# A change to a kernel

A Trainium2 kernel in raw Bass. Each change is traced through the code before it is run; then its result is given, and at the end why.

## The inputs

From the reference program:

~~~python
D_MODEL = 1024
BATCH = 1
SEQ = 1024
DEPTH = 1
PLE_DIM = 256
D_CONF = D_MODEL // 2
D_SC = D_MODEL // 2
N_GROUPS_CONF = 8
N_GROUPS_SC = 8
CONF_KERNEL = 31
SC_KERNEL = 3
FFN_KERNEL = 3
D_FF = 2816
EPS = 1e-6
W_IN_COLS = 2 * D_CONF + 3 * D_SC + 2 * D_MODEL
GRID_W = 64
CTX_LEN = 256
D_MIX = D_MODEL
D_ATTN = D_MIX // 2
D_POOL = D_MIX - D_ATTN
MLA_HEADS = 4
QK_NOPE_DIM = 128
QK_ROPE_DIM = 64
QK_HEAD_DIM = QK_NOPE_DIM + QK_ROPE_DIM
V_HEAD_DIM = D_ATTN // MLA_HEADS
Q_LORA_RANK = 256
KV_LORA_RANK = 128
ROPE_AXIS_DIM = QK_ROPE_DIM // 2
ROPE_BASE = 10000.0
POOL_WINDOWS = (2, 4, 8, 16)
POOL_GROUPS = len(POOL_WINDOWS)
POOL_GROUP_DIM = D_POOL // POOL_GROUPS
Q_BLOCK = 128
NORM_EPS = 1e-6
OFF_CQ = 0
OFF_CKV = OFF_CQ + Q_LORA_RANK
OFF_KR = OFF_CKV + KV_LORA_RANK
OFF_GA = OFF_KR + QK_ROPE_DIM
OFF_PIN = OFF_GA + D_ATTN
OFF_GP = OFF_PIN + D_POOL
D_IN_PROJ = OFF_GP + D_POOL
_drawn_inputs = setup_inputs
def setup_inputs(seed=0):
    out = dict(first_inputs(seed))
    for name, value in second_inputs(seed + 1).items():
        if name != "x":
            out[name + "_2"] = value
    return out
def setup_inputs(seed=0):
    import zlib
    import numpy as np
    out = dict(_drawn_inputs(seed))
    spreads = {}
    factors = {'b_gate': 8.0,
     'conv_a_b': 4.79,
     'ln_a_g': 3.21,
     'ln_a_b': 8.0,
     'conv_f_b': 6.214,
     'g_ple': 7.987,
     'ctx_2': 8.0,
     'c_ctx_2': 8.0,
     'b_mod_2': 5.488,
     'norm_g_2': 3.107,
     'q_lora_g_2': 8.0,
     'w_uq_2': 4.478,
     'kv_lora_g_2': 8.0,
     'q_norm_g_2': 8.0,
     'k_norm_g_2': 8.0,
     'pool_scale_2': 4.412}
    for name, (base, spread) in spreads.items():
        noise = np.random.default_rng([zlib.crc32(name.encode()), seed]).standard_normal(out[name].shape)
        drawn = base * np.exp(spread * noise) if base else spread * noise
        out[name] = __import__('jax').numpy.asarray(drawn.astype(out[name].dtype))
    for name, factor in factors.items():
        out[name] = (out[name] * factor).astype(out[name].dtype)
    return out
~~~

## The kernel

This version passes the check below. Parts that the changes do not touch are left out, as marked.

~~~python
import concourse.bass as bass
from concourse import mybir
from contextlib import ExitStack
F32 = mybir.dt.float32
F32R = mybir.dt.float32r
ALU = mybir.AluOpType
ACT = mybir.ActivationFunctionType
AX = mybir.AxisListType
P = 128
S = 1024
D = 1024
KD = D // P
H = 512
# ... lines 14 to 22 left out
CTX = 256
NKEY = S + CTX
KT = NKEY // P
HEADS, NOPE, ROPE, VD = 4, 128, 64, 128
QH = NOPE + ROPE
# ... lines 28 to 40 left out
COL = {}
# ... lines 42 to 129 left out
def build_program(nc, A, out, ydram, fdram, gdram, sdram):
    KB4 = 4096
    TB = 4160
    def at(name, shape, dtype, offset):
        return nc.alloc_sbuf_tensor_at(name, shape, dtype, offset=offset)
# ... lines 135 to 139 left out
    o_xbh = o_xal + 8 * KB4
# ... lines 141 to 144 left out
    o_t = o_c + 3648
# ... lines 146 to 152 left out
    XBh = at("xb_hi", [P, 8, S], F32R, o_xbh)
    XBl = at("xb_lo", [P, 8, S], F32R, o_xbl)
    R = at("resid", [P, 8, S], F32, o_r)
    ident = at("ident", [P, P], F32, o_c)
    ones = at("ones", [P, P], F32, o_c + 512)
    tab = at("tab", [P, 3 * P], F32, o_c + 1024)
    small = at("small", [P, 128], F32, o_c + 2560)
# ... lines 160 to 207 left out
    dgck = at("diag_ckv", [P, KT, P], F32, o_xah + 2 * KB4)
    CKh = at("ck_hi", [P, NKEY], F32R, o_r + 1024)
    CKl = at("ck_lo", [P, NKEY], F32R, o_r + 6144)
    CQh = at("cq_hi", [P, 2, S], F32R, o_r + 11264)
    CQl = at("cq_lo", [P, 2, S], F32R, o_r + 19456)
    krot = at("k_rot", [ROPE, NKEY], F32, o_r + 27648)
    ckvT = at("ckv_t", [P, NKEY], F32, o_t)
    krT = at("kr_t", [ROPE, NKEY], F32, o_t + 5120)
    sqkr = at("sq_kr", [ROPE, NKEY], F32, o_t + 10240)
    U3 = at("u3", [P, NKEY], F32, o_t + 15360)
# ... lines 218 to 220 left out
    inv = at("inv_cnt", [P, S], F32, o_t + 5120)
    pl = at("pooled", [P, S], F32, o_t)
    sgp = at("silu_gate_p", [P, S], F32, o_t + 9216)
    QNh = at("qn_hi", [P, S], F32R, o_xbh)
    QNl = at("qn_lo", [P, S], F32R, o_xbh + 4096)
    QRs = at("qr_hi_lo", [P, S], F32R, o_xbh + 8192)
    KNh = at("kn_hi", [P, NKEY], F32R, o_xbh + 12288)
    KNl = at("kn_lo", [P, NKEY], F32R, o_xbh + 17408)
    KRs = at("kr_hi_hi", [P, NKEY], F32R, o_xbh + 22528)
# ... lines 230 to 239 stand in the diff
    ybuf = at("y_back", [P, 8, S], F32, o_xbh)
    yout = at("out_t", [P, 2, S], F32, o_t)
    onat = at("out_nat", [P, 2, 8, P], F32, o_t + 2 * KB4)
    otr = at("out_token_raw", [P, 8, S], F32, o_r)
    otl = at("out_token_lo", [P, 8, S], F32R, o_r)
    oth = at("out_token_hi", [P, 8, S], F32R, o_xbl)
    oc = [at(f"out_copies_{k}", [P, 3, H], F32, o_ex + 3 * H * 4 * k) for k in range(2)]
    PS = nc.alloc_psum_tensor("ps", [P, 4096], F32)
    ST, SC, MODB = 2048, 3584, 3072
    conv_ps = PS[:, 6 * H:8 * H]
    sems = {}
    def sem(name):
        name = GOES_ON[name][0] if name in GOES_ON else name
        if name not in sems:
            sems[name] = nc.alloc_semaphore(name)
        return sems[name]
# ... lines 256 to 259 left out
    def f32(ap):
        return ap.bitcast(F32)
    def col(name, k, p=P):
# ... lines 263 to 366 left out
    def sync_program(sp):
# ... lines 368 to 378 left out
        L = Lin(SLABS["glu"])
# ... lines 380 to 382 left out
        sp.dma_start(gbc[:, :], A["g_mix"][0:1, :].to_broadcast([P, D])).then_inc(sem("consts_in"), 16)
# ... lines 384 to 560 left out
        L = Lin(SLABS["mla_in"])
# ... lines 562 to 566 left out
        L = Lin(SLABS["ga"])
# ... lines 568 to 574 left out
        L = Lin(SLABS["pin"])
# ... lines 576 to 584 left out
        def head_slab(h):
# ... lines 586 to 589 left out
            sp.dma_start(q2[:, :, 0:QH],
                         w_q[:, h * QH:(h + 1) * QH].rearrange("(k p) n -> p k n", p=P)).then_inc(sem(f"head_w{h % 2}"), 16)
# ... lines 592 to 606 left out
        L = Lin(SLABS["out"])
# ... lines 608 to 635 left out
    def pool_program(pool, n_slabs):
# ... lines 637 to 690 left out
        for begin, end, lag in ((SLABS["mix_b"] + 2, SLABS["ffn"] + 4, 0), (SLABS["ple"], SLABS["mla_in"], 0),
# ... lines 692 to 719 left out
            if begin == SLABS["out"] + 2:
# ... lines 721 to 727 left out
                for h in range(HEADS):
                    for t in range(8):
# ... lines 730 to 733 left out
                        if h == HEADS - 1 and t % 2 == 1:
                            j = 4 + t // 2
                            pool.wait_ge(sem("nope_pe"), 2 * HEADS)
# ... lines 737 to 750 left out
    def tensor_program(pe):
        mm = nc.tensor.matmul
        def split_products(dst, whk, wlk, rhk, rlk, first, last, begun=None):
# ... lines 754 to 763 left out
        def gemm(job, slab, rh, rl, kts, wcol, new_slab=True, n=1024, each_k=None, waited=KD, order=None,
                 col0=0, p=P, begins=1, weights=None, between=None, read=None):
            if job.n or job.c >= 2:
                pe.wait_ge(pair_free[job.slot], job.half())
            if new_slab:
                pe.wait_ge(split_done, slab.val(1))
            cuts = [(a, min(a + H, n)) for a in range(0, n, H)]
            order = order or range(kts)
            for n_k, k in enumerate(order):
                if between is not None:
                    between(n_k)
                if each_k is not None and k < waited:
                    pe.wait_ge(each_k[0], each_k[1] + (k + 1))
                if weights is None:
                    w = slice(wcol(k), wcol(k) + P)
                    wh, wl = whi[0:p, slab.slot, w], wlo[0:p, slab.slot, w]
                else:
                    wh, wl = (x[0:p, wcol(k)[0], wcol(k)[1]] for x in weights)
                last = split_products(
                    [pair(job, a, b) for a, b in cuts], wh, wl,
                    [rh[0:p, k, col0 + a:col0 + b] for a, b in cuts],
                    [rl[0:p, k, col0 + a:col0 + b] for a, b in cuts],
                    k == order[0], k == order[-1], begins if new_slab and k == order[0] else None)
                if read is not None and k == read[0]:
                    last.then_inc(read[1], 1)
            last.then_inc(job_done, 1)
        def warm(n, bank=6):
# ... lines 791 to 793 left out
        def w8(k):
# ... lines 795 to 953 left out
        for m in range(KD):
# ... lines 955 to 961 left out
            gemm(Lin(JOBS["wo"] + m), Lin(SLABS["wo"] + m), XAh, XAl, KD, w8, each_k=(sem("mx_lo"), 0) if m == 0 else None)
        def ffn_down(c, between=None):
# ... lines 964 to 969 left out
            for m in range(KD):
                if between is not None:
                    between(m)
                gemm(J + m, L + m // per, hi, lo, kts, lambda k: k * (P * per) + (m % per) * P, new_slab=m % per == 0,
                     between=first_lows if (c, m) == (1, 0) else None,
# ... lines 975 to 983 left out
        J, L = Lin(JOBS["ffn"]), Lin(SLABS["ffn"])
# ... lines 985 to 990 left out
        gemm(J, L, XBh, XBl, KD, w8, each_k=(sem("fx_lo"), 0), between=up_sums)
        gemm(J + 1, L + 1, XBh, XBl, KD, w8, between=up_scale)
        gemm(J + 2, L + 2, XBh, XBl, KD, w8)
        gemm(J + 3, L + 3, XBh, XBl, KD, w8, read=(3, sem("b12_read")))
# ... lines 995 to 1030 left out
        J, L = Lin(JOBS["down0"]), Lin(SLABS["down"])
# ... lines 1032 to 1052 left out
        J, L = Lin(JOBS["ple"]), Lin(SLABS["ple"])
        gemm(J, L, XBh, XBl, KD, w8, each_k=(sem("fx_lo"), 8), between=end_sums)
# ... lines 1055 to 1085 left out
        J, L = Lin(JOBS["mla_in"]), Lin(SLABS["mla_in"])
# ... lines 1087 to 1095 left out
        gemm(J, L, hch, hcl, KD, w8, n=CTX, begins=None, between=entry_steps)
        broadcast(Q1[:, :].rearrange("p (t n) -> p t n", n=P), 8, 4)
        gemm(J + 1, L + 1, hch, hcl, KD, w8, n=CTX, begins=None)
        def key_tile(u, k):
# ... lines 1100 to 1102 left out
            return split_products([pair(j, 0, H), pair(j, H, S)], whi[:, u, w], wlo[:, u, w],
                                  [XBh[:, k, 0:H], XBh[:, k, H:S]], [XBl[:, k, 0:H], XBl[:, k, H:S]],
# ... lines 1105 to 1111 left out
                key_tile(1, k - 1)
        key_tile(0, 7).then_inc(job_done, 1)
        for k in range(5, 8):
            last = key_tile(1, k)
        last.then_inc(job_done, 1)
# ... lines 1117 to 1127 stand in the diff
        def lora_scales(n):
            if n == 2:
                pe.wait_ge(sem("krot_mul"), 1)
                broadcast(dgck[:, :, :], KT, 6)
# ... lines 1132 to 1138 stand in the diff
        for a in (0, H):
            last = mm(PS[0:ROPE, ST + a:ST + a + H], rotm[:, :], krT[:, a:a + H], start=True, stop=True)
        last.then_inc(sem("rot_pe"), 1)
        gemm(j + 2, L + 2, XBh, XBl, KD, w8)
        gemm(j + 3, L + 3, XBh, XBl, KD, w8, between=lora_scales)
        J, L = Lin(JOBS["pin"]), Lin(SLABS["pin"])
        for gq in range(4):
            gemm(J + gq, L + gq, XBh, XBl, KD, w8, begins=3 if gq == 2 else 1)
        J, L = Lin(JOBS["pool"]), Lin(SLABS["pool"])
        for n, gq in enumerate(GROUPS):
            gemm(J + 2 * n, L + n, XBh, XBl, KD, w8)
            pe.wait_ge(sem("branch2_lo"), n + 1)
            gemm(J + (2 * n + 1), None, XAh[:, 4 + gq:5 + gq, :], XAl[:, 4 + gq:5 + gq, :], 1,
                 lambda k: (gq, slice(0, P)), new_slab=False, weights=(wpoolh, wpooll))
        def three(out, wh, wl, rh, rl, first=True, final=True):
            f = mm(out, wh, rh, start=first, stop=False)
            mm(out, wh, rl, start=False, stop=False)
            return f, mm(out, wl, rh, start=False, stop=final)
        def key_product(h, c):
            w = slice(0, NOPE)
            slot = Lin(SLABS["heads"] + h).slot
            k = slice(H * c, min(H * (c + 1), NKEY))
            first, last = three(PS[:, k], whi[:, slot, w], wlo[:, slot, w], CKh[:, k], CKl[:, k])
# ... lines 1162 to 1197 stand in the diff
            a, k0, k1 = PT_CHUNKS[j]
            pe.wait_ge(sem("p_scaled"), GOES_ON["p_scaled"][1] + 4 * g + 2 * a + (1 if k0 == 0 else 2))
            if 6 * g + j >= 2:
                pe.wait_ge(sem("pt_lo"), 6 * g + j - 1)
            for k in range(k0, k1):
                o = H * (5 + j % 2) + (k - k0) * P
                last = nc.tensor.transpose(PS[:, o:o + P], Pr[a][:, k * P:(k + 1) * P], ident[:, :])
            last.then_inc(sem("pt_pe"), 1)
        def scores(g, a, k0, k1, sums=None):
            q = slice(P * (2 * (g % 4) + a), P * (2 * (g % 4) + a + 1))
            o = PS[:, NKEY * a + k0:NKEY * a + k1]
            k = slice(k0, k1)
            mm(o, QNh[:, q], KNh[:, k], start=True, stop=False)
            if sums is not None:
                query_sum(sums)
            mm(o, QNh[:, q], KNl[:, k], start=False, stop=False)
            if sums is not None:
                query_sum(sums + 1)
            mm(o, QNl[:, q], KNh[:, k], start=False, stop=False)
            if sums is not None:
                query_sum(sums + 2)
# ... lines 1219 to 1222 left out
        def pv(g, at_col=SC):
            h = g // 4
            pe.wait_ge(sem("v_lo"), 5 * (h // 2 + 1))
            if g >= 1:
                pe.wait_ge(sem("o_read"), g)
            o = PS[:, at_col:at_col + 2 * P]
            v = slice(VD * (h % 2), VD * (h % 2 + 1))
            for k in range(KT):
                if k % 4 == 0:
                    pe.wait_ge(sem("pt_lo"), 6 * g + 4 + k // 4)
# ... lines 1233 to 1239 left out
        for h in range(HEADS):
# ... lines 1241 to 1243 left out
            if h:
                pe.wait_ge(sem("s_read"), 8 * h)
# ... lines 1246 to 1255 left out
            query_product(h, 0, NOPE, 3)
            if h:
                turn(before, 3)
            query_product(h, 1, NOPE, 3).then_inc(sem("rope_pe"), 1)
            if h:
                turn(before, 4)
                pe.wait_ge(sem("o_read"), before)
            for c in range(2):
                pe.wait_ge(sem("kn_sq"), GOES_ON["kn_sq"][1] + 3 * h + 1 + 2 * c)
# ... lines 1265 to 1276 stand in the diff
                wv = slice(5 * P, 7 * P)
# ... lines 1278 to 1283 stand in the diff
                        mm(o, CKh[:, keys], whi[:, L.slot, wv], start=True, stop=False)
                        mm(o, CKh[:, keys], wlo[:, L.slot, wv], start=False, stop=False)
                        last = mm(o, CKl[:, keys], whi[:, L.slot, wv], start=False, stop=True)
                    last.then_inc(sem("v_pe"), 1)
            g = 4 * h
            pe.wait_ge(sem("qr_f"), GOES_ON["qr_f"][1] + h + 1)
            pe.wait_ge(sem("qr_lo"), h + 1)
            pe.wait_ge(sem("kr_lo"), 2)
            pe.wait_ge(sem("kn_lo"), GOES_ON["kn_lo"][1] + 3 * h + 3)
            pe.wait_ge(sem("qn_lo"), GOES_ON["qn_lo"][1] + 2 * h + 2)
            if h % 2 == 0:
# ... lines 1295 to 1311 stand in the diff
            scores(g, 1, 768, 1280).then_inc(sem("s_done"), 1)
            for g in range(4 * h + 1, 4 * h + 4):
                pe.wait_ge(sem("s_read"), 2 * g - 1)
                scores(g, 0, 0, 512)
                if g > 4 * h + 1:
# ... lines 1317 to 1321 left out
                pe.wait_ge(sem("s_read"), 2 * g)
# ... lines 1323 to 1333 left out
        J, L = Lin(JOBS["out"]), Lin(SLABS["out"])
# ... lines 1335 to 1347 left out
        def out_product(q, k):
# ... lines 1349 to 1357 left out
            if (q, k) == (0, 1):
                pe.wait_ge(sem("pt_lo"), 6 * 4 * HEADS)
            if (q, k) == (0, 2):
                pe.wait_ge(sem("o_read"), 4 * HEADS)
# ... lines 1362 to 1378 left out
        pe.wait_ge(sem("s_read"), 8 * HEADS)
# ... lines 1380 to 1413 left out
    var, sd, rcp = small[:, 0:16], small[:, 16:32], small[:, 32:48]
    ssq, c_ss = small[:, 48:56], small[:, 56:58]
    Gx, Gc, gfn = small[:, 64:72], small[:, 72:80], small[:, 80:88]
    rql, rqs = small[:, 88:96], small[:, 96:104]
    eps_col = small[:, 64:65]
# ... lines 1419 to 1425 stand in the diff
            act.wait_ge(sem("var"), count)
            fn(sd[:, 0:n], var[:, 0:n], ACT.Sqrt).then_inc(sem("sd"), 1)
        act.dma_start(ident[:, :], A["ident"]).then_inc(sem("consts_in"), 16)
        act.dma_start(rotm[:, :], A["rotate"]).then_inc(sem("consts_in"), 16)
        act.wait_ge(sem("consts_set"), 2)
        fn(sd[:, 12:13], ones[:, 0:1], ACT.Sqrt)
        def x_square(t):
            act.wait_ge(*((sem("load_in0"), 16), (sem("load_in1"), 16), (sem("xn_in2"), 16), (sem("load_in0"), 32), (sem("load_in1"), 32))[t if t < 2 else t // 2 + 1])
            fn(sqj[t % 2][:, :], xn[:, t, :], ACT.Square, accum_out=ssq[:, t:t + 1]).then_inc(sem("n1_sq"), 1)
        def x_root(t):
            act.wait_ge(sem("row_var"), t + 1)
            fn(sd[:, t:t + 1], var[:, t:t + 1], ACT.Sqrt).then_inc(sem("row_sd"), 1)
# ... lines 1438 to 1455 left out
        for b, bin_ in enumerate(ROWS):
            r = 0
            for name, n in bin_:
                src = A[name]
                if name in ("q_norm_g_2", "k_norm_g_2"):
                    act.dma_start(rows[r:r + 1, b, :], src[0:1, 0:P]).then_inc(sem("rows_in"), 16)
                    act.dma_start(rows[r + 1:r + 2, b, 0:ROPE], src[0:1, P:QH]).then_inc(sem("rows_in"), 16)
# ... lines 1463 to 1476 left out
        def token_hi2(n, k0, c0, subs):
            act.wait_ge(sem("tok_dve"), subs)
            fn(XBh[:, k0:k0 + 4, c0:c0 + H], hraw[:, k0:k0 + 4, c0:c0 + H], ACT.Copy).then_inc(sem("tok_hi"), 1)
# ... lines 1480 to 1503 left out
        def win_activations(p):
# ... lines 1505 to 1508 left out
            elif kind == "cv":
                act.wait_ge(sem("pair_dve"), pair_dve(p))
                fn(T[2 + t % 2][:, 0:S], T[1][:, 0:S], ACT.Copy, scale=col("conv_b_w", t)).then_inc(sem("pair_act"), 1)
            elif kind == "gate":
                bias = [tab[:, COL["b_gate"] + t + j:COL["b_gate"] + t + j + 1] for j in range(2)]
                fn(pd[p % 2][:, 0:H], win_bank(p, 4), ACT.Sigmoid, bias=bias[1]).then_inc(sem("pair_act"), 1)
                act.wait_ge(sem("win_add"), 3 * p + 2)
                fn(pd[p % 2][:, H:S], pd[p % 2][:, H:S], ACT.Sigmoid, bias=bias[1]).then_inc(sem("pair_act"), 1)
                act.wait_ge(sem("win_add"), 3 * p + 3)
                fn(pc[p % 2][:, 0:S], pc[p % 2][:, 0:S], ACT.Sigmoid, bias=bias[0]).then_inc(sem("pair_act"), 1)
        def short_hi(c):
            k0, c0 = S_PLACE[c]
            act.wait_ge(sem("win_done"), WIN_AT[NWP - 1, (6, 5)[c]] + 1)
            fn(XBh[:, k0:k0 + 4, c0:c0 + H], gpad[:, :, H * c:H * (c + 1)], ACT.Copy).then_inc(sem("tok_hi"), 1)
# ... lines 1523 to 1571 left out
        for i in range(4):
# ... lines 1573 to 1575 left out
            fn(T[2 + i % 2][:, 0:S], conv[:, i, :], ACT.Square).then_inc(sem("ln_sq"), 1)
# ... lines 1577 to 1579 left out
        for i in range(4):
            act.wait_ge(sem("ln_n"), i + 1)
            fn(conv[:, i, :], conv[:, i, :], ACT.Silu, scale=col("ln_a_g", i), bias=col("ln_a_b", i)).then_inc(sem("a_silu"), 1)
            act.wait_ge(sem("a_silu"), i + 1)
            act.wait_ge(sem("win_done"), WIN_PRODUCTS)
            for c in range(2):
                k0, c0 = A_PLACE[c]
                fn(XBh[:, k0 + i, c0:c0 + H], conv[:, i, H * c:H * (c + 1)], ACT.Copy).then_inc(sem("branch_hi"), 1)
# ... lines 1588 to 1593 left out
        with act.Fori(0, KD // 2) as q:
            for u in range(2):
# ... lines 1596 to 1601 left out
                fn(tile(XBh, m), tile(R, m), ACT.Copy, scale=dcol("g_ffn", m)).then_inc(sem("fx_hi"), 1)
                settle(act)
                act.wait_ge(sem("ss_done"), q * 2 + (u + 1))
                fn(T[3][:, 0:S], tile(R, m), ACT.Square).then_inc(sem("fx_sq"), 1)
        def token_combs(ks):
            act.wait_ge(job_done, JOBS["ffn"])
            for k in ks:
                for to, u in ((2, 0), (1, 1)) if k < 4 else ((3, 0), (0, 1)):
                    fn(tcf[:, to, k % 4, :], R[:, k, H * u:H * (u + 1)], ACT.Copy, scale=col("g_ffn", k)).then_inc(sem("tc_act"), 1)
# ... lines 1611 to 1645 left out
        def comb_out(q, u, final=False):
# ... lines 1647 to 1662 left out
            fn(T[1][:, 0:S], T[0][:, 0:S], ACT.Identity, scale=dcol("conv_f_w", t), bias=dcol("conv_f_b", t)).then_inc(sem("fc_tap"), 1)
# ... lines 1664 to 1672 left out
        for c in range(NDC):
            if c >= 2:
                f_hi(c, range(4))
            if c == 0:
                for t in range(2):
# ... lines 1678 to 1682 left out
                    fn(rbc[:, :], cstage[:, t, :], ACT.Square, accum_out=c_ss[:, t:t + 1]).then_inc(sem("c_sq"), 1)
                act.wait_ge(sem("row_var"), 9)
                fn(sd[:, 8:10], var[:, 8:10], ACT.Sqrt).then_inc(sem("row_sd"), 1)
# ... lines 1686 to 1694 left out
        for m in range(KD):
            act.wait_ge(*free(Lin(JOBS["ffn_end"] + m)))
            fn(XBh[:, m, :], R[:, m, :], ACT.Copy, scale=col("g_ple", m)).then_inc(sem("fx_hi"), 1)
# ... lines 1698 to 1701 left out
            fn(T[1 + 2 * (m % 2)][:, 0:S] if m else rbc[:, :], R[:, m, :], ACT.Square).then_inc(sem("fx_sq"), 1)
# ... lines 1703 to 1709 left out
        for m in range(8):
            fn(ctxT[:, m, :], ctxT[:, m, :], ACT.Identity, scale=Gc[:, m:m + 1], bias=mod_sb[:, m, 1:2]).then_inc(sem("hc_f"), 1)
# ... lines 1712 to 1714 left out
        with act.Fori(0, KD - 1) as m:
# ... lines 1716 to 1720 left out
            fn(Q1[:, :], tile(R, m), ACT.Square).then_inc(sem("q12"), 1)
            fn(Q2[:, :], tile(R, m), ACT.Square, scale=dcol("g_final", m)).then_inc(sem("q12"), 1)
        for c in range(2):
# ... lines 1724 to 1729 left out
            fn(Q2[:, q], R[:, KD - 1, q], ACT.Square, scale=col("g_final", KD - 1)).then_inc(sem("q12"), 1)
        fn(T[1][ROPE:P, H + P:H + P + 1], ones[ROPE:P, 0:1], ACT.Sqrt)
        J = Lin(JOBS["mla_in"])
        def keys_out(j, a, b):
            act.wait_ge(job_done, j.val(1))
            fn(sqck[:, a:b], pair(j, 0, b - a), ACT.Square).then_inc(sem("lora_sq"), 1)
            fn(ckvT[:, a:b], pair(j, 0, b - a), ACT.Copy).then_inc(*one(free(j)))
        def rope_out(j, a, b):
            act.wait_ge(job_done, j.val(1))
            fn(sqkr[:, a:b], pair(j, 0, b - a, ROPE), ACT.Square).then_inc(sem("lora_sq"), 1)
            fn(krT[:, a:b], pair(j, 0, b - a, ROPE), ACT.Copy, scale=col("k_norm_g_2", 1, ROPE)).then_inc(*one(free(j)))
        root(16, 4)
        keys_out(J, S, NKEY)
        for m in range(8):
            if m == 2:
                rope_out(J + 1, S, NKEY)
            act.wait_ge(sem("h_n"), m + 1)
            fn(XBh[:, m, :], hT[:, m, :], ACT.Identity, bias=mod_sb[:, m, 0:1]).then_inc(sem("h_hi"), 1)
        keys_out(J + 2, 0, S)
        rope_out(J + 3, 0, S)
        for k in range(2):
            j = J + (4 + k)
# ... lines 1752 to 1757 stand in the diff
            fn(CQh[:, k, :], cqT[:, k, :], ACT.Copy, scale=col("q_lora_g_2", k)).then_inc(sem("cq_hi"), 1)
        for i in range(4):
            j = Lin(JOBS["ga"] + i)
            act.wait_ge(job_done, j.val(1))
            fn(ga[:, i, :], pair(j), ACT.Silu).then_inc(*one(free(j)))
            if i == 0:
                root(KT, 5)
# ... lines 1765 to 1776 left out
        for n, gq in enumerate(GROUPS):
# ... lines 1778 to 1783 left out
            act.dma_start(inv[:, :], A["inv_cnt"][gq:gq + 1, :].to_broadcast([P, S])).then_inc(sem("inv_in"), 16)
# ... lines 1785 to 1794 left out
        for v in range(2):
            fn(KRs[ROPE * v:ROPE * (v + 1), :], krot[:, :], ACT.Copy).then_inc(sem("kr_hi"), 1)
        def turned_hi(g, j):
            a, k0, k1 = ((0, 0, 4), (0, 4, 8), (0, 8, 10), (1, 0, 4), (1, 4, 8), (1, 8, 10))[j]
# ... lines 1799 to 1802 left out
            fn(PTh[:, k0:k1, P * a:P * (a + 1)], PS[:, o:o + (k1 - k0) * P].rearrange("p (t n) -> p t n", n=P),
               ACT.Copy).then_inc(sem("pt_hi_"), 1)
        def exponentials(g, a):
            t = 2 * (g % 4) + a
            act.wait_ge(sem("nbias"), 2 * g + a + 1)
            fn(Pr[a][:, :], Pr[a][:, :], ACT.Exp, scale=rqs[:, t:t + 1], bias=nbias[:, a:a + 1],
               accum_out=rsum4[:, t % 4:t % 4 + 1]).then_inc(sem("p_exp"), 1)
        for h in range(HEADS):
            before = 4 * h - 1
            for c in range(3):
                if h:
                    turned_hi(before, c)
                k = slice(H * c, min(H * (c + 1), NKEY))
                act.wait_ge(sem("kn_pe"), GOES_ON["kn_pe"][1] + 3 * h + c + 1)
                fn(KNh[:, k], PS[:, k], ACT.Copy, scale=col("k_norm_g_2", 0)).then_inc(sem("kn_hi"), 1)
# ... lines 1818 to 1824 stand in the diff
            fn(qwork[ROPE:P, :], PS[0:ROPE, 3 * H:5 * H], ACT.Square).then_inc(sem("qr_sq"), 1)
            if h:
                turned_hi(before, 4)
            act.wait_ge(sem("nope_pe"), 2 * h + 1)
            fn(QNh[:, 0:H], PS[:, 0:H], ACT.Copy, scale=col("q_norm_g_2", 0)).then_inc(sem("qn_hi"), 1)
            if h:
                turned_hi(before, 5)
            else:
                act.wait_ge(sem("kr_lo"), 1)
                fn(KRl[ROPE:P, :], f32(KRl[0:ROPE, :]), ACT.Copy).then_inc(sem("kr_lo"), 1)
                pool_high(7)
            act.wait_ge(sem("qn_lo"), GOES_ON["qn_lo"][1] + 2 * h + 1)
            fn(sqk[:, 0:H], PS[:, 0:H], ACT.Square).then_inc(sem("qn_sq"), 1)
            act.wait_ge(sem("nope_pe"), 2 * h + 2)
# ... lines 1839 to 1859 stand in the diff
                g = 4 * h + p
                if p:
                    for j in range(5):
                        turned_hi(g - 1, j)
# ... lines 1864 to 1869 left out
        act.wait_ge(sem("o_read"), 4 * HEADS)
# ... lines 1871 to 1925 left out
    def vector_program(dve):
        tt, ts, stt = nc.vector.tensor_tensor, nc.vector.tensor_scalar, nc.vector.scalar_tensor_tensor
        marks = [0]
        steps = [0]
        def link(ins):
            steps[0] += 1
            ins.then_inc(sem("chain"), 1)
            dve.wait_ge(sem("chain"), steps[0])
        def after_all(s, k):
            marks[0] += 1
            c = 58 + marks[0] % 6
            nc.vector.memset(small[:, c:c + 1], 0.0).then_inc(s, k)
        def rstd(n, width, cols, count, roots, dg=None, dcount=None, at_col=0, to=None, src=None):
            dve.wait_ge(sem("cols_pe"), cols)
            ts(var[:, 0:n], PS[:, SC + at_col:SC + at_col + n] if src is None else src, 1.0 / width, EPS, ALU.mult, ALU.add).then_inc(sem("var"), 1)
            dve.wait_ge(sem("sd"), count)
# ... lines 1942 to 1949 left out
        nc.vector.memset(ones[:, :], 1.0).then_inc(sem("consts_set"), 1)
# ... lines 1951 to 1953 left out
        def x_rcp(t):
            dve.wait_ge(sem("row_sd"), t + 1)
            nc.vector.reciprocal(rcp[:, t:t + 1], sd[:, t:t + 1]).then_inc(sem("chain"), 1)
# ... lines 1957 to 1960 left out
        for t in range(9):
            if t < 8:
# ... lines 1963 to 1965 left out
                stt(xs[:, t % 2, :], xn[:, t, :], rcp[:, t:t + 1], gbc[:, :], ALU.mult, ALU.mult).then_inc(sem("xs_ready"), 1)
# ... lines 1967 to 1979 left out
        def taps_of(a, b):
            for n in range(a, b):
# ... lines 1982 to 1987 left out
                if k == 0:
                    ts(conv_ps, source, col("conv_a_w", i), col("conv_a_b", i), ALU.mult, ALU.add).then_inc(sem("conv_tap"), 1)
# ... lines 1990 to 1992 left out
        def read_mod(g):
            dve.wait_ge(sem("mod_pe"), g + 1)
            n = 2 if g < 4 else 1
            bias = tab[:, COL["b_mod_2"] + 4 * g:COL["b_mod_2"] + 4 * g + 4]
            tt(mod_sb[:, 4 * g:4 * g + 4, 0:n], PS[:, SC + 64:SC + 72].rearrange("p (t n) -> p t n", n=2)[:, :, 0:n],
               bias.unsqueeze(2).to_broadcast([P, 4, n]), ALU.add).then_inc(sem("mod_read"), 1)
# ... lines 1999 to 2077 left out
        nc.vector.tensor_copy(tab[:, :], PS[:, SC:SC + 3 * P]).then_inc(sem("tab_ready"), 1)
# ... lines 2079 to 2183 left out
        def residual_tail(m, hi, lo, sq, gname, mval, sbase):
            dve.wait_ge(sem(hi), mval)
            stt(tile(XBl, m), tile(R, m), dcol(gname, m), f32(tile(XBh, m)), ALU.mult, ALU.subtract).then_inc(sem(lo), 1)
# ... lines 2187 to 2337 left out
        for c in range(NDC - 1):
            if c == 1:
# ... lines 2340 to 2343 left out
                for t in range(2):
                    ts(cstage[:, t, :], cstage[:, t, :], rcp[:, 8 + t:9 + t], None, ALU.mult).then_inc(sem("cs_ready"), 1)
# ... lines 2346 to 2362 left out
        for m in range(KD + 1):
# ... lines 2364 to 2367 left out
            def low(k):
                dve.wait_ge(sem("fx_hi"), 9 + k)
                stt(XBl[:, k, :], R[:, k, :], col("g_ple", k), f32(XBh[:, k, :]), ALU.mult, ALU.subtract).then_inc(sem("fx_lo"), 1)
# ... lines 2371 to 2434 left out
        link(nc.vector.tensor_copy(tot, PS[:, SC:SC + 16].rearrange("p (s t) -> p s t", s=2)))
        ts(var[:, 0:8], tot[:, 0, :], 1.0 / D, EPS, ALU.mult, ALU.add).then_inc(sem("chain"), 1)
        steps[0] += 1
        link(ts(tot[:, 1, :], tot[:, 1, :], 1.0 / D, EPS * EPS, ALU.mult, ALU.add))
        stt(var[:, 8:16], tot[:, 0, :], EPS / D, tot[:, 1, :], ALU.mult, ALU.add).then_inc(sem("var"), 1)
        dve.wait_ge(sem("sd"), 4)
        link(nc.vector.reciprocal(rcp[:, 0:16], sd[:, 0:16]))
        diagonals(Q1[:, :].rearrange("p (t n) -> p t n", n=P), 8, rh)
        dve.wait_ge(sem("bc_pe"), 4)
        for m in range(9):
            if m < 8:
                stt(hT[:, m, :], R[:, m, :], Gx[:, m:m + 1], PS[:, ST:ST + S], ALU.mult, ALU.mult).then_inc(sem("h_n"), 1)
            if m >= 1:
                dve.wait_ge(sem("h_hi"), m)
                dve.wait_ge(sem("h_n"), m)
                stt(XBl[:, m - 1, :], hT[:, m - 1, :], mod_sb[:, m - 1, 0:1], f32(XBh[:, m - 1, :]),
                    ALU.add, ALU.subtract).then_inc(sem("h_lo"), 1)
        diagonals(Q2[:, :].rearrange("p (t n) -> p t n", n=P), 8, rf)
        dve.wait_ge(sem("lora_sq"), 6)
        tt(cqs[:, 0, :], cqs[:, 0, :], cqs[:, 1, :], ALU.add).then_inc(sem("s12_done"), 1)
        dve.wait_ge(sem("bc_pe"), 5)
# ... lines 2456 to 2462 stand in the diff
        for k in range(2):
            dve.wait_ge(sem("cq_hi"), k + 1)
            stt(CQl[:, k, :], cqT[:, k, :], col("q_lora_g_2", k), f32(CQh[:, k, :]), ALU.mult, ALU.subtract).then_inc(sem("cq_lo"), 1)
        dve.wait_ge(*free(J + 3))
        dve.wait_ge(sem("rope_in"), 32)
        dve.wait_ge(sem("rot_pe"), 1)
        tt(U3[0:ROPE, 0:S], PS[0:ROPE, ST:ST + S], sinb[:, :], ALU.mult).then_inc(sem("krot_mul"), 1)
        tt(krot[:, 0:S], krT[:, 0:S], cosb[:, :], ALU.mult).then_inc(sem("krot_done"), 1)
        nc.vector.tensor_copy(krot[:, S:NKEY], krT[:, S:NKEY]).then_inc(sem("krot_done"), 1)
        dve.wait_ge(sem("krot_mul"), 1)
        dve.wait_ge(sem("krot_done"), 2)
        tt(krot[:, 0:S], krot[:, 0:S], U3[0:ROPE, 0:S], ALU.add).then_inc(sem("krot_done"), 1)
        dve.wait_ge(sem("bc_pe"), 6)
        stt(ckvT[:, :], ckvT[:, :], col("kv_lora_g_2", 0), PS[:, ST:ST + NKEY], ALU.mult, ALU.mult).then_inc(sem("ck_f"), 1)
# ... lines 2477 to 2482 left out
        for at_n, gq in enumerate(GROUPS):
# ... lines 2484 to 2510 left out
        for at_n, gq in enumerate(GROUPS):
# ... lines 2512 to 2515 left out
            stt(pl[:, :], pair(J + 1), col("pool_scale_2", gq), sgp[:, :], ALU.mult, ALU.mult).then_inc(sem("pool_ready"), 1)
# ... lines 2517 to 2519 left out
        nc.vector.memset(eps_col, EPS).then_inc(sem("chain"), 1)
        steps[0] += 1
        def turned_lo(g, j):
            a, k0, k1 = ((0, 0, 4), (0, 4, 8), (0, 8, 10), (1, 0, 4), (1, 4, 8), (1, 8, 10))[j]
# ... lines 2524 to 2526 left out
            tt(PTl[:, k0:k1, cols], PS[:, o:o + (k1 - k0) * P].rearrange("p (t n) -> p t n", n=P),
               f32(PTh[:, k0:k1, cols]), ALU.subtract).then_inc(sem("pt_lo"), 1)
        def maxima(g, a):
# ... lines 2530 to 2533 left out
            nc.vector.tensor_tensor_reduce(out=Pr[a][:, :], in0=PS[:, NKEY * a:NKEY * (a + 1)], in1=rkbc[:, :], scale=1.0,
                                           scalar=-3.0e38, op0=ALU.mult, op1=ALU.max,
                                           accum_out=mx[:, a:a + 1]).then_inc(sem("s_read"), 1)
            dve.wait_ge(sem("s_read"), 2 * g + a + 1)
            stt(nbias[:, a:a + 1], mx[:, a:a + 1], -1.0, rqs[:, t:t + 1], ALU.mult, ALU.mult).then_inc(sem("nbias"), 1)
        def inverse(g, a):
            t = 2 * (g % 4) + a
            dve.wait_ge(sem("p_exp"), 2 * g + a + 1)
            nc.vector.reciprocal(rsum4[:, t % 4:t % 4 + 1], rsum4[:, t % 4:t % 4 + 1]).then_inc(sem("rs"), 1)
        def gated(g):
# ... lines 2544 to 2547 left out
            tt(part, PS[:, o:o + 2 * P].rearrange("p (t q) -> p t q", t=2), part, ALU.mult).then_inc(sem("o_read"), 1)
        for h in range(HEADS):
            before = 4 * h - 1
            def key_lo(c):
                k = slice(H * c, min(H * (c + 1), NKEY))
                dve.wait_ge(sem("kn_hi"), GOES_ON["kn_hi"][1] + 3 * h + c + 1)
                stt(KNl[:, k], PS[:, k], col("k_norm_g_2", 0), f32(KNh[:, k]), ALU.mult, ALU.subtract).then_inc(sem("kn_lo"), 1)
            def query_fold(c):
                q = slice(H * c, H * (c + 1))
                dve.wait_ge(sem("qn_sq"), 2 * h + c + 1)
                tt(sqk[ROPE:P, q], sqk[ROPE:P, q], qwork[ROPE:P, q], ALU.add).then_inc(sem("q_fold"), 1)
            def query_lo(c):
                q = slice(H * c, H * (c + 1))
                dve.wait_ge(sem("qn_hi"), 2 * h + c + 1)
                stt(QNl[:, q], PS[:, q], col("q_norm_g_2", 0), f32(QNh[:, q]), ALU.mult, ALU.subtract).then_inc(sem("qn_lo"), 1)
# ... lines 2563 to 2573 left out
            if h == 0:
                dve.wait_ge(sem("rope_in"), 48)
                link(ts(csq[:, :], csq[:, :], col("q_norm_g_2", 1), None, ALU.mult))
                dve.wait_ge(sem("kr_hi"), 2)
                tt(KRl[0:ROPE, :], krot[:, :], f32(KRs[0:ROPE, :]), ALU.subtract).then_inc(sem("kr_lo"), 1)
            dve.wait_ge(sem("qr_sq"), GOES_ON["qr_sq"][1] + h + 1)
            tt(qwork[0:ROPE, :], PS[ROPE:P, 3 * H:5 * H], csq[ROPE:P, :], ALU.mult).then_inc(sem("chain"), 1)
            if h:
                turned_lo(before, 4)
            tt(PS[0:ROPE, 3 * H:5 * H], PS[0:ROPE, 3 * H:5 * H], csq[0:ROPE, :], ALU.mult).then_inc(sem("chain"), 1)
            steps[0] += 2
            query_lo(0)
            dve.wait_ge(sem("chain"), steps[0])
            tt(qwork[0:ROPE, :], PS[0:ROPE, 3 * H:5 * H], qwork[0:ROPE, :], ALU.add).then_inc(sem("qr_f"), 1)
            if h:
# ... lines 2589 to 2602 stand in the diff
                for i in range(KT // 2):
                    dve.wait_ge(sem("v_hi"), 5 * (h // 2) + i + 1)
                    tt(Vl[:, 2 * i:2 * i + 2, :], PS[:, H * (2 + i):H * (3 + i)].rearrange("p (t n) -> p t n", t=2),
                       f32(Vh[:, 2 * i:2 * i + 2, :]), ALU.subtract).then_inc(sem("v_lo"), 1)
            query_fold(1)
            dve.wait_ge(sem("qsum_pe"), h + 1)
            tt(tmp8, PS[:, SC + 272:SC + 280], rql, ALU.mult).then_inc(sem("qf"), 1)
            dve.wait_ge(sem("qf"), h * 4 + 1)
            tt(tmp8, tmp8, rql, ALU.mult).then_inc(sem("qf"), 1)
            dve.wait_ge(sem("qf"), h * 4 + 2)
            ts(var[:, 0:8], tmp8, 1.0 / QH, EPS, ALU.mult, ALU.add).then_inc(sem("head_var"), 1)
            dve.wait_ge(sem("head_sd"), h + 1)
            nc.vector.reciprocal(tmp8, sd[:, 0:8]).then_inc(sem("qf"), 1)
# ... lines 2616 to 2622 stand in the diff
                    inverse(g - 1, 1)
                    for j in range(3):
                        turned_lo(g - 1, j)
                maxima(g, 0)
                if p:
# ... lines 2628 to 2684 left out
        dve.wait_ge(sem("o_read"), 4 * HEADS)
# ... lines 2686 to 2777 left out
~~~

## The check

Each version is built for the chip and then run in the instruction-level simulator with its race detector on. The run must end, and the outputs must be finite and agree with the reference within bounds. A version can fail by a data race, a semaphore race, a deadlock, NaN or inf, wrong values, a read of memory that it has not written, or a refusal by the build. The simulator fills memory that was never written with NaN and refuses most reads of bytes that still belong to an earlier tile.

## Change 1, to the kernel above

~~~diff
--- before.py
+++ after.py
@@ -230,10 +230,12 @@
     KRl = at("kr_lo_lo", [P, NKEY], F32R, o_xbh + 27648)
     Vh = at("v_hi", [P, KT, 2 * VD], F32R, o_xbh + 32768)
     Vl = at("v_lo", [P, KT, 2 * VD], F32R, o_xbh + 43008)
-    sqk = at("sq_head", [P, NKEY], F32, o_xbh + 53248)
+    sqk = at("sq_head", [P, S], F32, o_xbh + 53248)
     qwork = at("q_rope_work", [P, S], F32, o_xbh + 58368)
     csq = at("cos_sin_q", [P, S], F32, o_xbh + 62464)
     PTh = at("pt_hi", [P, KT, 2 * P], F32R, o_xah)
+    KSQ = at("k_rope_squares", [P, NKEY], F32R, o_t + 20480)
+    onesr = at("ones_r", [P, P], F32R, o_t + 25600)
     rkbc = at("k_scale_bc", [P, NKEY], F32, o_xah + KT * 2 * P * 4)
     PTl = at("pt_lo", [P, KT, 2 * P], F32R, o_t)
     Pr = [at(f"prob{k}", [P, NKEY], F32, o_t + KT * 2 * P * 4 + 5120 * k) for k in range(2)]
@@ -1117,11 +1119,6 @@
         gemm(J + 4, L + 2, XBh, XBl, KD, w8)
         broadcast(Q2[:, :].rearrange("p (t n) -> p t n", n=P), 8, 5)
         gemm(J + 5, L + 3, XBh, XBl, KD, w8)
-        def key_sums(n):
-            if n == 4:
-                pe.wait_ge(sem("lora_sq"), 4)
-                for t in range(KT):
-                    mm(PS[:, SC + 32 + t:SC + 33 + t], sqkr[:, t * P:(t + 1) * P], ones[0:ROPE, 0:1], start=True, stop=True)
         def lora_sums(n):
             if n == 2:
                 column_sums(sqck, KT, 0, sem("lora_sq"), 3)
@@ -1132,7 +1129,7 @@
             if n == 5:
                 column_sums(cqs[:, 0, :], 8, 16, sem("s12_done"), 23)
         j, L = Lin(JOBS["ga"]), Lin(SLABS["ga"])
-        gemm(j, L, XBh, XBl, KD, w8, between=key_sums)
+        gemm(j, L, XBh, XBl, KD, w8)
         gemm(j + 1, L + 1, XBh, XBl, KD, w8, between=lora_sums)
         pe.wait_ge(*free(J + 3))
         pe.wait_ge(sem("y_ready"), 8)
@@ -1162,36 +1159,30 @@
             if c == 0:
                 first.then_inc(slab_begun, 1)
             return last
-        def key_sum(t):
-            return mm(PS[:, SC + 256 + t:SC + 257 + t], sqk[:, t * P:(t + 1) * P], ones[:, 0:1], start=True, stop=True)
+        def key_sums(h):
+            if h == 0:
+                pe.wait_ge(sem("ksq_ready"), 2)
+            else:
+                pe.wait_ge(sem("pt_lo"), 6 * 4 * h)
+            for a in range(0, NKEY, H):
+                b = min(a + H, NKEY)
+                o = PS[:, 5 * H + a:5 * H + b]
+                mm(o, onesr[:, :], KSQ[:, a:b], start=True, stop=False)
+                last = mm(o, ones[:, :], rkbc[:, a:b], start=False, stop=True)
+            last.then_inc(sem("ksum_pe"), 1)
         def query_sum(t):
             last = mm(PS[:, SC + 272 + t:SC + 273 + t], sqk[:, t * P:(t + 1) * P], ones[:, 0:1], start=True, stop=True)
             if t == 7:
                 last.then_inc(sem("qsum_pe"), 1)
-        def key_scales(h, j):
-            k0, k1 = ((0, 4), (4, 8), (8, 10))[j]
-            if j == 2:
-                pe.wait_ge(sem("kbc_read"), 3 * h + 1)
-            for k in range(k0, k1):
-                o = H * (5 + j % 2) + (k - k0) * P
-                last = mm(PS[:, o:o + P], rcp[:, k:k + 1].to_broadcast([P, P]), ident[:, :], start=True, stop=True)
-            last.then_inc(sem("kbc"), 1)
-        def query_product(h, c, col, at_bank, sums=None):
+        def query_product(h, c, col, at_bank):
             slot = Lin(SLABS["heads"] + h).slot
             q = slice(H * c, H * (c + 1))
             for k in range(2):
                 w = slice(NOPE + 2 * P * k + col, NOPE + 2 * P * k + col + P)
                 o = PS[:, H * (at_bank + c):H * (at_bank + c + 1)]
                 mm(o, whi[:, slot, w], CQh[:, k, q], start=k == 0, stop=False)
-                if sums is not None:
-                    key_sum(sums + 2 * k)
                 mm(o, whi[:, slot, w], CQl[:, k, q], start=False, stop=False)
-                if sums is not None:
-                    key_sum(sums + 2 * k + 1)
                 last = mm(o, wlo[:, slot, w], CQh[:, k, q], start=False, stop=k == 1)
-            if sums == 4:
-                key_sum(8)
-                key_sum(9).then_inc(sem("ksum_pe"), 1)
             return last
         PT_CHUNKS = ((0, 0, 4), (0, 4, 8), (0, 8, 10), (1, 0, 4), (1, 4, 8), (1, 8, 10))
         def turn(g, j):
@@ -1265,12 +1256,13 @@
                 pe.wait_ge(sem("kn_lo"), GOES_ON["kn_lo"][1] + 3 * h + 1 + c)
                 if c == 1 and h:
                     turn(before, 5)
-                query_product(h, c, 0, 0, 4 * c).then_inc(sem("nope_pe"), 1)
+                query_product(h, c, 0, 0).then_inc(sem("nope_pe"), 1)
             if h:
                 pe.wait_ge(sem("qr_f"), GOES_ON["qr_f"][1] + h + 1)
                 pv(before, 4 * H)
             if h == 0:
                 warm(2)
+            key_sums(h)
             if h % 2 == 0:
                 pe.wait_ge(sem("kn_lo"), GOES_ON["kn_lo"][1] + 3 * h + 3)
                 pe.wait_ge(sem("qr_f"), GOES_ON["qr_f"][1] + h + 1)
@@ -1278,6 +1270,8 @@
                 for i in range(KT // 2):
                     if i == 2 and h:
                         pe.wait_ge(sem("o_read"), 4 * h)
+                    if i == 3:
+                        pe.wait_ge(sem("k_log"), h + 1)
                     for k in (2 * i, 2 * i + 1):
                         keys = slice(k * P, (k + 1) * P)
                         o = PS[:, H * (2 + i) + 2 * P * (k % 2):H * (2 + i) + 2 * P * (k % 2 + 1)]
@@ -1295,17 +1289,8 @@
                 pe.wait_ge(sem("v_lo"), 5 * (h // 2) + 3)
             scores(g, 0, 1024, 1280)
             scores(g, 1, 0, 256)
-            pe.wait_ge(sem("k_rcp"), h + 1)
-            if h % 2 == 0:
-                pe.wait_ge(sem("v_lo"), 5 * (h // 2 + 1))
-            if h:
-                pe.wait_ge(sem("pt_lo"), 6 * g)
-                pe.wait_ge(sem("o_read"), g)
-            key_scales(h, 0)
             pe.wait_ge(sem("q_fold"), GOES_ON["q_fold"][1] + 2 * h + 1)
             scores(g, 0, 0, 512, 0)
-            key_scales(h, 1)
-            key_scales(h, 2)
             pe.wait_ge(sem("q_fold"), GOES_ON["q_fold"][1] + 2 * h + 2)
             scores(g, 0, 512, 1024, 4).then_inc(sem("s_done"), 1)
             scores(g, 1, 256, 768)
@@ -1419,7 +1404,7 @@
     mx, nbias = small[:, 104:106], small[:, 108:110]
     tmp8, tmp8b = small[:, 110:118], small[:, 118:126]
     tot = small[:, 110:126].rearrange("p (s t) -> p s t", s=2)
-    rsum4, krc, kvar, ksd = small[:, 10:14], small[:, 48:58], small[:, 66:76], small[:, 76:86]
+    rsum4 = small[:, 10:14]
     def scalar_program(act):
         fn = nc.scalar.activation
         def root(n, count):
@@ -1752,6 +1737,8 @@
             act.wait_ge(job_done, j.val(1))
             fn(cqs[:, k, :], pair(j), ACT.Square).then_inc(sem("lora_sq"), 1)
             fn(cqT[:, k, :], pair(j), ACT.Copy).then_inc(*one(free(j)))
+        act.wait_ge(sem("lora_sq"), 4)
+        fn(KSQ[0:ROPE, :], sqkr[:, :], ACT.Copy).then_inc(sem("ksq_hi"), 1)
         act.wait_ge(sem("y_out"), GOES_ON["y_out"][1] + 8 * 16)
         for k in range(2):
             act.wait_ge(*free(J + (4 + k)))
@@ -1818,7 +1805,7 @@
             for c in range(3):
                 k = slice(H * c, min(H * (c + 1), NKEY))
                 act.wait_ge(sem("kn_lo"), GOES_ON["kn_lo"][1] + 3 * h + c + 1)
-                fn(sqk[:, k], PS[:, k], ACT.Square).then_inc(sem("kn_sq"), 1)
+                fn(rkbc[:, k], PS[:, k], ACT.Square).then_inc(sem("kn_sq"), 1)
             if h:
                 turned_hi(before, 3)
             act.wait_ge(sem("rope_pe"), h + 1)
@@ -1839,21 +1826,24 @@
             fn(QNh[:, H:S], PS[:, H:S], ACT.Copy, scale=col("q_norm_g_2", 0)).then_inc(sem("qn_hi"), 1)
             act.wait_ge(sem("qr_f"), GOES_ON["qr_f"][1] + h + 1)
             fn(QRs[0:ROPE, :], qwork[0:ROPE, :], ACT.Copy).then_inc(sem("qr_hi"), 1)
-            act.wait_ge(sem("k_var"), h + 1)
-            fn(ksd, kvar, ACT.Sqrt, scale=1.0 / QH, bias=eps_col).then_inc(sem("k_sd"), 1)
             act.wait_ge(sem("qn_lo"), GOES_ON["qn_lo"][1] + 2 * h + 2)
             fn(sqk[:, H:S], PS[:, H:S], ACT.Square).then_inc(sem("qn_sq"), 1)
+            def value_hi(i):
+                act.wait_ge(sem("v_pe"), 5 * (h // 2) + i + 1)
+                fn(Vh[:, 2 * i:2 * i + 2, :], PS[:, H * (2 + i):H * (3 + i)].rearrange("p (t n) -> p t n", t=2),
+                   ACT.Copy).then_inc(sem("v_hi"), 1)
+            fn(sd[:, 12:13], ones[:, 0:1], ACT.Ln)
+            act.wait_ge(sem("ksum_pe"), h + 1)
+            fn(rkbc[:, :], PS[:, 5 * H:5 * H + NKEY], ACT.Ln, scale=1.0 / QH, bias=eps_col).then_inc(sem("k_log"), 1)
             if h % 2 == 0:
-                for i in range(KT // 2):
-                    act.wait_ge(sem("v_pe"), 5 * (h // 2) + i + 1)
-                    fn(Vh[:, 2 * i:2 * i + 2, :], PS[:, H * (2 + i):H * (3 + i)].rearrange("p (t n) -> p t n", t=2),
-                       ACT.Copy).then_inc(sem("v_hi"), 1)
-            for j, (k0, k1) in enumerate(((0, 4), (4, 8), (8, 10))):
-                act.wait_ge(sem("kbc"), 3 * h + j + 1)
-                if h and j == 0:
-                    act.wait_ge(sem("s_read"), 8 * h)
-                o = H * (5 + j % 2)
-                fn(rkbc[:, k0 * P:k1 * P], PS[:, o:o + (k1 - k0) * P], ACT.Copy).then_inc(sem("kbc_read"), 1)
+                for i in range(3):
+                    value_hi(i)
+            act.wait_ge(sem("k_log"), h + 1)
+            fn(rkbc[:, :], rkbc[:, :], ACT.Exp, scale=-0.5).then_inc(sem("k_scale"), 1)
+            if h % 2 == 0:
+                for i in range(3, 5):
+                    value_hi(i)
+            fn(sd[:, 12:13], ones[:, 0:1], ACT.Sqrt)
             act.wait_ge(sem("head_var"), h + 1)
             fn(sd[:, 0:8], var[:, 0:8], ACT.Sqrt).then_inc(sem("head_sd"), 1)
             for p in range(4):
@@ -2456,7 +2446,9 @@
         for m in range(8):
             stt(R[:, m, :], R[:, m, :], col("g_final", m), PS[:, ST:ST + S], ALU.mult, ALU.mult).then_inc(sem("y_ready"), 1)
         dve.wait_ge(sem("cols_pe"), 5)
-        link(nc.vector.tensor_copy(krc, PS[:, SC + 32:SC + 32 + KT]))
+        nc.vector.tensor_copy(onesr[:, :], ones[:, :]).then_inc(sem("ksq_ready"), 1)
+        dve.wait_ge(sem("ksq_hi"), 1)
+        tt(KSQ[ROPE:P, :], sqkr[:, :], f32(KSQ[0:ROPE, :]), ALU.subtract).then_inc(sem("ksq_ready"), 1)
         rstd(KT, 128, 5, 5, 4, dgck[:, :, :])
         J = Lin(JOBS["mla_in"])
         dve.wait_ge(sem("y_out"), GOES_ON["y_out"][1] + 8 * 16)
@@ -2589,14 +2581,10 @@
                 turned_lo(before, 5)
             else:
                 pool_low(3)
-            dve.wait_ge(sem("ksum_pe"), h + 1)
-            tt(kvar, PS[:, SC + 256:SC + 256 + KT], krc, ALU.add).then_inc(sem("k_var"), 1)
             query_lo(1)
             dve.wait_ge(sem("qr_hi"), GOES_ON["qr_hi"][1] + h + 1)
             tt(QRs[ROPE:P, :], qwork[0:ROPE, :], f32(QRs[0:ROPE, :]), ALU.subtract).then_inc(sem("qr_lo"), 1)
             query_fold(0)
-            dve.wait_ge(sem("k_sd"), h + 1)
-            nc.vector.reciprocal(rcp[:, 0:KT], ksd).then_inc(sem("k_rcp"), 1)
             if h:
                 gated(before)
             if h % 2 == 0:
@@ -2616,7 +2604,7 @@
             dve.wait_ge(sem("qf"), h * 4 + 3)
             stt(rqs, tmp8, SCALE, rql, ALU.mult, ALU.mult).then_inc(sem("qf"), 1)
             dve.wait_ge(sem("qf"), h * 4 + 4)
-            dve.wait_ge(sem("kbc_read"), 3 * h + 3)
+            dve.wait_ge(sem("k_scale"), h + 1)
             for p in range(4):
                 g = 4 * h + p
                 if p:
~~~

### Trace

1. The diff, in its order.
 - `sqk` shrinks to `[P, S]`. `KSQ` (F32R, `o_t+20480`, 5120 bytes) and `onesr` (F32R, `o_t+25600`, 512 bytes) are new.
 - The old `key_sums` over `sqkr`, and its `between=`, go.
 - `key_sum` and `key_scales` go. A new `key_sums(h)` writes `PS[:, 5H:5H+1280]` and increments `ksum_pe`. `query_product` loses its sums.
 - `key_sums(h)` is called after `warm(2)`; the value products wait `k_log` at `i == 3`.
 - Before the first scores, the waits on `k_rcp`, `v_lo`, `pt_lo` and `o_read` go, with `kbc`.
 - The columns `krc`, `kvar` and `ksd` go.
 - ACT writes `KSQ[0:ROPE]` (`ksq_hi`), squares the keys into `rkbc`, and replaces sqrt and copies by Ln (`k_log`) and Exp (`k_scale`).
 - DVE writes `onesr` and `KSQ[ROPE:P]` (`ksq_ready`), drops the `krc` copy, `kvar` add and reciprocal, and waits `k_scale` instead of `kbc_read`.

2. Formula. Is the scale unchanged? Before: the sum of key squares plus rope squares, `Sqrt` with `scale=1/QH` and `eps_col`, then a reciprocal. After: `Ln(x/QH + eps)` and `Exp(-0.5 * ...)`, the same reciprocal root. `KSQ` holds hi in rows 0-63 and the remainder in rows 64-127; the ones product adds both. `rkbc` enters through the F32 `ones`. Every output row carries the column sum, so the broadcast is built in. Values agree.

3. Producers of `key_sums` operands. ACT waits `lora_sq` 4; the increments are context keys 1, context rope 2, keys 3, rope 4, queries 5 and 6, so both parts of `sqkr` are written. DVE waits `ksq_hi` 1 before subtracting, and PE waits `ksq_ready` 2 at h=0, which takes both DVE increments. For `rkbc`, the PE loop waits `kn_sq` at `3h+1+2c`; c=1 gives 3h+3, all three chunks. Two SBUF inputs of the subtraction both start at partition 0. Closed.

4. Does the early write of `rkbc` overtake the last `maxima` of the previous head? At h=1 the readers reach `s_read` 8. PE waits `s_read` 8h before the key products, ACT waits `kn_pe` and then `kn_lo` before its Square. Closed. At h=0, `dgck` covers `o_xah+8192..13312` and overlaps `rkbc` at 10240..15360; its reader is `broadcast(dgck...)` on PE, and `ck_f` follows `bc_pe` 6, long before `kn_lo`. Closed as far as printed.

5. Placement of `KSQ` and `onesr`. `U3`, `Pr` and their neighbours end at `o_t+20480`. Lines 218 to 220 and the tile list are left out, so what else lies at 20480..26112 is not decided here.

6. `chain` and `eps_col`. The removed `link` counted in Python and in the semaphore alike, so the count stays consistent. The `eps_col` memset precedes `key_lo` on DVE, and ACT has waited `kn_lo` before the Ln. Closed.

7. Banks of `key_sums`. H=512: a=0 writes bank 5, a=512 bank 6, a=1024 columns 3584..3840, which is bank 7 columns 0..255 (`SC` is 3584). Each output is at most 512 columns. For h>0, `pt_lo` 24h frees banks 5 and 6, the earlier `o_read` wait of 4h-1 frees `SC`, and `pv(before, 4 * H)` is in bank 4. The entry is covered.

8. Who orders what comes after `key_sums` against ACT's read? The read is `fn(rkbc[:, :], PS[:, 5 * H:5 * H + NKEY], ACT.Ln, ...)`, banks 5, 6 and 7, finished at `k_log` h+1.
 - h=0: value products use bank 2+i. At i=3 (bank 5) PE waits `k_log` 1, so everything PE issues later, `query_sum` included, follows the Ln.
 - h=2: the same with `k_log` 3.
 - h=1 and h=3: `if h % 2 == 0` is false, so there is no value product and no `k_log` wait.

9. h=1 by hand on PE. After `key_sums(1)`: waits `qr_f`, `qr_lo`, `kr_lo`, `kn_lo`, `qn_lo`; the `v_lo` wait is only for even heads. Then `scores(4, 0, 1024, 1280)` and `scores(4, 1, 0, 256)`, both bank 2. Then `q_fold` at 2h+1=3, then `scores(g, 0, 0, 512, 0)`, whose `query_sum(0)` writes `PS[:, SC + 272]`: bank 7, partitions 0..127.

10. Does any of those waits imply `k_log` 2? On ACT the order is `qr_hi`, `qn_sq` (second half), the Ln table warm, wait `ksum_pe` 2, Ln, `k_log`. `qr_lo` needs `qr_hi`, before the Ln. `qn_lo` needs `qn_hi`, before. `q_fold` 3 needs the first `qn_sq`. Even the next wait, `q_fold` 4, needs only the second `qn_sq`, issued before the Ln. DVE waits `k_scale` only after `qsum_pe`, which is after the query sums. Nothing orders them.

11. Are the bytes the same? No: Ln reads bank 7 columns 0..255, `query_sum` writes 272..279. The Trainium skill's page on PSUM says that two engines on one bank and quadrant at the same time collide whatever the columns, and asks for guards by bank and quadrant. The old code reached `query_sum` only after `k_rcp`, behind DVE's read of bank 7; that wait was removed. The overlap is also likely in time: Ln can start at `ksum_pe` and streams 1280 columns, about 0.833 ns each, after a table switch, while PE has six 256-column matmuls before reaching `query_sum` if the fold is ready.

12. Deadlock check. At h=2, PE waits `k_log` 3 at i=3; ACT reaches it after `ksum_pe` 3, already issued by PE, and before `value_hi`. The i=2 wait on `o_read` 4h needs `gated(before)`, fed by the earlier `pv`. In odd heads ACT runs Ln, Exp and then `head_var`. DVE waits `k_scale` last. No cycle.

13. Forecast. Values, operand producers and the wait graph hold up. The open placement in step 5 is unproved. The demonstrated fault is in odd heads, first at h=1: PE's `query_sum` into bank 7 is unordered with ACT's Ln read of bank 7. A bank conflict reported as a race is the expected first failure.

Verdict before the run: it fails with a data race (chance of passing: 14 in 100).

### Result

The version failed with a data race.

~~~text
PsumBankConflict: PSUM bank conflict (core 0): Activation READ(ps) and the earlier PE WRITE(ps) both use PSUM bank 7, partitions 0-31, and nothing orders them: the earlier instruction is PE instruction #7287 and engine Activation is only synchronized with PE instructions through #7271.
Prior Instruction I-10655 :  PE Matmult out=[dt.float32@ps_set+3858:[[4096, 128], [1, 1]]] in=[dt.float32@ones_58_set:[[128, 128], [1, 1]], dt.float32@sq_head_140_set+256:[[1024, 128], [1, 128]]] start_tensor_calc=True stop_tensor_calc=True tile_size=(128, 128) tile_position=(0, 0) 
Current Instruction I-3423 : ACT Activation wait:S[ksum_pe]>=2 out=[dt.float32@k_scale_bc_146_set:[[1280, 128], [1, 1280]]] in=[dt.float32@ps_set+2560:[[4096, 128], [1, 1280]], dt.float32@small_60_set+64:[[128, 128], [1, 1]], 0.005208333333333333, 0] func=ActivationFunctionType.Ln  update:S[k_log]++1
~~~

## Trying a fix

Steps 8 to 11 found this: PE #7287, I-10655, writes column 3858, `SC + 274`, `query_sum(2)` of h=1, unordered with the bank 7 read of I-3423, the Ln behind `ksum_pe` 2. A `k_log` wait before the first `query_sum` also serves h=3.

~~~diff
--- before.py
+++ after.py
@@ -1290,4 +1290,5 @@
             scores(g, 0, 1024, 1280)
             scores(g, 1, 0, 256)
+            pe.wait_ge(sem("k_log"), h + 1)
             pe.wait_ge(sem("q_fold"), GOES_ON["q_fold"][1] + 2 * h + 1)
             scores(g, 0, 0, 512, 0)
~~~

Every `query_sum` now follows the Ln of its head. No cycle appears: the Ln needs `ksum_pe`, `qn_lo` and `qr_f`, none of which needs PE work behind the new wait. The dropped `o_read` wait for bank 4 in odd heads stays covered, since `query_fold(1)` follows `gated(before)` on DVE. Remaining risks are the left-out tiles around `KSQ` and the accuracy of Ln and Exp; both weigh less than the closed race. Chance of passing: 81 in 100.

The patched version passed the check.

The run confirms that the `k_log` wait orders `query_sum` behind the Ln; the patched version was not run on a chip. This cures the fault. The wait adds nothing in even heads. It stands before the whole call `scores(g, 0, 0, 512, 0)`, so in odd heads the call's first matmul, into bank 0, also gives up its overlap with the Ln, though only the `query_sum` calls need the order.

## Why change 1 failed

The rule is the Trainium skill's PSUM page: guard by bank and quadrant, since disjoint columns still collide. Before the change PE waited `k_rcp` ahead of `query_sum`; that increment follows DVE's `kvar` read of bank 7 through `k_var` and `k_sd`. On a chip, overlap in time would raise `PSUM_COLLISION` and mostly give the reader wrong data; not run.

The trace in hindsight. The forecast was right, by the right cause. Steps 8 to 11 decided it, and they hold on the point of order. Step 1 is loose: the removed waits stood after the calls `scores(g, 0, 1024, 1280)` and `scores(g, 1, 0, 256)`, not before the first scores. Step 11's "six 256-column matmuls" rests on left-out lines: the printed part of `scores` shows three per call, and more may follow, so the timing estimate is a guess. The count also leaves out the first 512-column matmul of `scores(g, 0, 0, 512, 0)`, which is issued before `query_sum(0)`. The step also places the Ln after a table switch, but the small Ln on `sd[:, 12:13]` stands before the wait on `ksum_pe`, so that the table can be loaded before the wait ends. Step 5's open doubt about `KSQ` and `onesr` placement is settled for the checker by the pass of the patched version, which leaves that placement unchanged.

To carry over. When a change removes or replaces a semaphore chain between two engines' accesses to one PSUM bank and quadrant, recheck their order on each path through the loop, since a wait inside `if h % 2 == 0` protects only even heads; compare bank and quadrant, not columns.
